# A change to a kernel

A Trainium2 kernel in raw Bass. Each change is traced through the code before it is run; then its result is given, and at the end why.

## The inputs

From the reference program:

~~~python
D_MODEL = 1024
BATCH = 1
SEQ = 2048
DEPTH = 1
CTX_LEN = 256
GRID_W = 64
D_MIX = D_MODEL
HEAD_DIM = 64
D_POOL = D_MIX // 4
D_RWKV = (D_MIX - D_POOL) // 2
D_HGRN = D_MIX - D_POOL - D_RWKV
POOL_WINDOWS = (2, 4, 8, 16)
N_POOL_GROUPS = len(POOL_WINDOWS)
POOL_GROUP = D_POOL // N_POOL_GROUPS
H_RWKV = D_RWKV // HEAD_DIM
H_HGRN = D_HGRN // HEAD_DIM
LORA_W = 64
LORA_A = 64
N_DIR = 2
HGRN_CHUNK = 32
D_RWKV_IN = 3 * D_RWKV + N_DIR * (LORA_W + LORA_A)
D_IN = D_POOL + D_RWKV_IN + 2 * D_HGRN + N_DIR * D_HGRN + D_MIX
ALPHA = float((2 * DEPTH) ** 0.25)
BETA = float((8 * DEPTH) ** -0.25)
LN_EPS = 1e-5
GN_EPS = 64e-5
RMS_EPS = 1e-6
DEPTH_2 = 2
INNER = D_MODEL
A_WIDTH = INNER // 2
B_WIDTH = INNER - A_WIDTH
B_HEADS = B_WIDTH // HEAD_DIM
B_KV_HEADS = B_HEADS // 4
KV_WIDTH = B_KV_HEADS * HEAD_DIM
CONV_WIDTH = 31
Q_BLOCK = 128
ROPE_THETA = 10000.0
C_WIDTH = INNER // 2
C_GROUPS = 4
C_GROUP_DIM = C_WIDTH // C_GROUPS
D_WIDTH = INNER - C_WIDTH
NA_ROWS = 8
def setup_inputs(seed=0):
    out = dict(first_inputs(seed))
    for name, value in second_inputs(seed + 1).items():
        if name != "x":
            out[name + "_2"] = value
    return out
def setup_inputs(seed=0):
    import zlib
    import numpy as np
    out = dict(_drawn_inputs(seed))
    spreads = {}
    factors = {'ctx': 3.826,
     'c_ctx': 3.764,
     'mod_b': 3.835,
     'pool_scale': 4.452,
     'rwkv_w_up': 3.406,
     'rwkv_a0': 8.0,
     'rwkv_gn_g': 7.727,
     'rwkv_gn_b': 8.0,
     'hgrn_norm_g': 7.279,
     'ln_b': 2.872,
     'ctx_2': 4.484,
     'ab_b_ada_2': 8.0,
     'ab_norm_g_2': 8.0,
     'ab_conv_b_2': 8.0,
     'ab_ln_g_2': 8.0,
     'ab_ln_b_2': 8.0,
     'ab_q_norm_g_2': 8.0,
     'ab_k_norm_g_2': 8.0,
     'cd_b_ada_2': 8.0,
     'cd_norm_g_2': 6.981,
     'cd_rpb_2': 8.0}
    for name, (base, spread) in spreads.items():
        noise = np.random.default_rng([zlib.crc32(name.encode()), seed]).standard_normal(out[name].shape)
        drawn = base * np.exp(spread * noise) if base else spread * noise
        out[name] = jnp.asarray(drawn.astype(out[name].dtype))
    for name, factor in factors.items():
        out[name] = (out[name] * factor).astype(out[name].dtype)
    return out
~~~

## The kernel

This version passes the check below. Parts that the changes do not touch are left out, as marked.

~~~python
from contextlib import ExitStack
import numpy as np
import concourse.bass as bass
from concourse import mybir
from concourse.alu_op_type import AluOpType as ALU
F32 = mybir.dt.float32
F32R = mybir.dt.float32r
ACT = mybir.ActivationFunctionType
AX = mybir.AxisListType.X
ds = bass.ds
P = 128
D = 1024
# ... lines 13 to 17 left out
HD = 64
# ... lines 19 to 121 left out
def project_rwkv(nc, s, hT, wv, out, chunks_lat, first_part, row0, shift, w0, w_up, a0, a_up, k_k, k_a, r_k, head_ones, seg, R, E, bonusT, saved):
    W = 2 * P
    NI = MT_R * CH // 2
    ITEMS = [divmod(i, CH // 2) for i in range(NI)]
    TILES = [row0 + 9, row0 + 10] + [row0 + x for m in range(MT_R) for x in (m, 3 + m, 6 + m)]
# ... lines 127 to 130 left out
    CHUNKS = chunks_lat + [(SEQ, CTX)]
# ... lines 132 to 162 left out
    side = [s.ctx.enter_context(nc.psum_tensor(f"{s.name}_side{x}", [P, NT], F32)) for x in range(3)]
# ... lines 164 to 171 left out
    with nc.Block() as block:
# ... lines 173 to 350 left out
        def _(dve):
# ... lines 352 to 400 left out
            def main(i):
# ... lines 402 to 428 left out
                for d in range(2):
                    dve.wait_ge(exps, 2 * i + d + 1)
                    dve.wait_ge(step, aa)
                    at = HD - 1 if d == 0 else 0
# ... lines 433 to 466 left out
def norm_project(nc, name, x_lat, x_ctx, mod, gain, w, out, groups, ident, eps, later=(), conv=None, rwkv=None):
    NLAT, NCTX = SEQ // P, CTX // P
    TILES = [(x_lat, n, 0, n * P) for n in range(NLAT)] + [(x_ctx, n, 1, SEQ + n * P) for n in range(NCTX)]
    N = len(TILES)
    MC = 384
# ... lines 472 to 474 left out
    HK = KT // 2
    CHUNKS = [(c * NT, NT) for c in range(SEQ // NT)] + [(SEQ, CTX)]
    with ExitStack() as ctx:
# ... lines 478 to 505 left out
        with ExitStack() as ctx1:
# ... lines 507 to 526 left out
            ps = [ctx1.enter_context(nc.psum_tensor(f"{name}n_tr{u}", [P, KT, P], F32)) for u in range(2)]
            if later:
# ... lines 529 to 533 left out
                mp = [ctx1.enter_context(nc.psum_tensor(f"{name}n_mod{u}", [P, NT], F32)) for u in range(2)]
# ... lines 535 to 544 left out
            with nc.Block() as block:
                @block.sync
                def _(sp):
                    def load_x(t):
                        src, n, _, _ = TILES[t]
                        if t >= NX:
                            sp.wait_ge(xn_full, t - NX + 1)
                        sp.dma_start(x[t % NX][:], src[n * P:(n + 1) * P, :]).then_inc(x_full[t % NX], 16)
# ... lines 553 to 592 left out
                def _(pe):
                    def piece(q):
# ... lines 595 to 597 left out
                        for x in (2 * q, 2 * q + 1):
                            pe.wait_ge(mw_full[x % 3], (x // 3 + 1) * 16)
                            for k in range(HK):
                                mm = nc.tensor.matmul(mp[q % 2][QUARTERS[k], 0:n], cond_act[:, l, x % 2 * HK + k, :], mw[x % 3][:, k, 0:n],
                                                      start=(x % 2 == 0), stop=(x % 2 == 1))
                            mm.then_inc(mw_free, 1)
                    def early(j):
# ... lines 605 to 612 left out
                        for k in range(h * KT // SHARES, (h + 1) * KT // SHARES):
                            mm = split_product(nc, e_ps[e][c % 2][:, 0:cnt], [a[:, k, :] for a in w_part[e]],
                                               [a[:, k, t0:t0 + cnt] for a in hT], k == 0, k == KT - 1)
                        if h == SHARES - 1:
                            mm.then_inc(e_full[e], 1)
# ... lines 618 to 637 left out
                def _(act):
# ... lines 639 to 651 left out
                    def load_x(t):
                        src, n, _, _ = TILES[t]
                        act.wait_ge(xn_full, t - NX + 1)
                        act.dma_start(x[t % NX][:], src[n * P:(n + 1) * P, :]).then_inc(x_full[t % NX], 16)
# ... lines 656 to 700 left out
                    if later:
                        early_store((N - LAG - 4) // 4)
                        for c in range((N - LAG - 4 + 3) // 4, PER_TILE):
                            early_out(c)
                            if c == PER_TILE - 1:
                                act.wait_ge(w_full[1], 16)
                                nc.scalar.copy(w_part[0][0][:], w_next).then_inc(w_high, 1)
                            early_store(c)
                        act.wait_ge(e_out[0], 16 * PER_TILE)
                    else:
                        for c in range((N - LAG - 2 + 3) // 4, PER_TILE):
                            early_out(c)
                            if c == PER_TILE - 1:
                                act.wait_ge(w_full[0], 32)
                                nc.scalar.copy(w_part[0][0][:], w_sb[0][:]).then_inc(w_high, 1)
# ... lines 716 to 719 left out
                def _(pool):
# ... lines 721 to 731 left out
                    for t in range(N):
                        to = slice(TILES[t][3], TILES[t][3] + P)
# ... lines 734 to 737 left out
                        split_high(nc.gpsimd, hT[0][:, :, to], hf[t % 2][:]).then_inc(high_ready, 1)
                        pool.wait_ge(high_ready, t + 1)
                        split_low(nc.gpsimd, hT[1][:, :, to], hf[t % 2][:], hT[0][:, :, to]).then_inc(split, 1)
# ... lines 741 to 745 left out
                def _(dve):
# ... lines 747 to 786 left out
                    def half(t):
                        dve.wait_ge(tr_full, t + 1)
                        if t >= 2:
                            dve.wait_ge(split, t - 1)
                        r = TILES[t][2]
                        for k in range(KT // 2, KT):
                            e = nc.vector.tensor_scalar(hf[t % 2][:, k, :], ps[t % 2][:, k, :], fac[:, r, k:k + 1], mv[:, r, 0, k:k + 1],
                                                        ALU.mult, ALU.add)
                        e.then_inc(h_part, 1)
# ... lines 796 to 808 left out
                    for t in range(N):
# ... lines 810 to 812 left out
                        if t and gain is not None:
                            half(t - 1)
# ... lines 815 to 818 left out
                    if gain is not None:
                        half(N - 1)
# ... lines 821 to 842 left out
        if conv:
            conv_w, conv_b, conv_out = conv
            K, R, HALF = conv_w.shape[0], conv_w.shape[0] // 2, SEQ // 2
            PARTS = [[(0, HALF, 0, HALF + R, R, 0)], [(HALF, HALF, HALF - R, SEQ, 0, 0), (SEQ, CTX, SEQ, CTX, R, HALF + 2 * R)]]
            SPAN = [HALF, HALF + 2 * R + CTX]
            PADS = [[(0, R)], [(HALF + R, HALF + 3 * R), (HALF + 3 * R + CTX, HALF + 4 * R + CTX)]]
            GROUPS = [(t, half) for t in range(4) for half in range(2)]
# ... lines 850 to 855 left out
            wt, cb = s.sb("wt", [P, 4, K]), s.sb("cb", [P, 4])
            taps_in, val_in, gate_in = s.sem("taps_in"), s.sems("val_in", 2), s.sem("gate_in")
            padded, gated, tap_done, conv_ready, conv_stored = s.sem("padded"), s.sem("gated"), s.sem("tap_done"), s.sem("conv_ready"), s.sems("conv_stored", 2)
            LOADS = [sum(len(PARTS[half]) for i, (_, half) in enumerate(GROUPS[:n]) if i % 2 == n % 2) for n in range(len(GROUPS) + 2)]
            GATES = [sum(len(PARTS[half]) for _, half in GROUPS[:n]) for n in range(len(GROUPS) + 1)]
            TAPS = [(K + 1) * n for n in range(len(GROUPS) + 1)]
        with nc.Block() as block:
            @block.sync
            def _(sp):
                def load_group(i):
                    t, half = GROUPS[i]
# ... lines 867 to 872 left out
                    for _, _, lo, hi, at, base in PARTS[half]:
                        n = hi - lo if base == 0 else hi
                        sp.dma_start(cu[i % 2][:, base + at:base + at + n], out[t * P:(t + 1) * P, lo:lo + n]).then_inc(val_in[i % 2], 16)
                        sp.dma_start(cg[:, base + at:base + at + n], out[(4 + t) * P:(5 + t) * P, lo:lo + n]).then_inc(gate_in, 16)
                def keep_taps(i):
                    t, half = GROUPS[i]
                    sp.wait_ge(tap_done, TAPS[i + 1])
                    for t0, n, _, _, _, base in PARTS[half]:
                        at = base
                        sp.dma_start(conv_out[t * P:(t + 1) * P, t0:t0 + n], cy[i % 2][:, at:at + n]).then_inc(conv_stored[i % 2], 16)
                for n in range(EARLY + 2, M):
# ... lines 884 to 886 left out
                    if conv and n == EARLY + 2:
                        for t in range(4):
                            sp.dma_start(wt[:, t, :], conv_w[:, t * P:(t + 1) * P].rearrange("k p -> p k"), allow_slow_non_contiguous=True).then_inc(taps_in, 16)
# ... lines 890 to 911 left out
            def _(pe):
                for n in range(EARLY, M):
                    pe.wait_ge(w_split, n + 1)
                    for c, (t0, cnt) in chunks(n):
                        if uses(n, c):
                            pe.wait_ge(b_free[c], uses(n, c))
                        for k in range(KT):
                            mm = split_product(nc, ps[c][:, 0:cnt], [a[:, k, :] for a in w_part[n % 2]], [a[:, k, t0:t0 + cnt] for a in hT],
                                               k == 0, k == KT - 1)
                        mm.then_inc(b_full[c], 1)
            def copy_out(eng, copy, n, mine):
                if n >= EARLY + 2:
                    eng.wait_ge(o_out[n % 2], (n - EARLY) // 2 * 16)
                for c, (t0, cnt) in chunks(n):
                    if c in mine:
                        eng.wait_ge(b_full[c], uses(n, c) + 1)
                        copy(o[n % 2][:, t0:t0 + cnt], ps[c][:, 0:cnt]).then_inc(b_free[c], 1)
            @block.vector
            def _(dve):
                def convolve(i):
                    t, half = GROUPS[i]
# ... lines 933 to 935 left out
                    for lo, hi in PADS[half]:
# ... lines 937 to 940 left out
                    for _, _, lo, hi, at, base in PARTS[half]:
                        n = hi - lo if base == 0 else hi
                        a = slice(base + at, base + at + n)
# ... lines 944 to 948 left out
                    for k in range(K):
                        src, dst = u[:, k:k + SPAN[half]], (cz if k % 2 else y)[:, 0:SPAN[half]]
                        if k == 0:
                            x = nc.vector.tensor_scalar(dst, src, wt[:, t, 0:1], cb[:, t:t + 1], ALU.mult, ALU.add)
                        elif k == 1:
                            dve.wait_ge(tap_done, TAPS[i])
                            x = nc.vector.tensor_scalar(dst, src, wt[:, t, 1:2], None, ALU.mult)
                        else:
                            dve.wait_ge(tap_done, TAPS[i] + k - 1)
                            x = nc.vector.scalar_tensor_tensor(dst, src, wt[:, t, k:k + 1], dst, ALU.mult, ALU.add)
# ... lines 959 to 963 left out
                    nc.vector.tensor_tensor(y[:, 0:SPAN[half]], y[:, 0:SPAN[half]], cz[:, 0:SPAN[half]], ALU.add).then_inc(tap_done, 1)
# ... lines 965 to 984 left out
            def _(act):
                def store_chunk(k):
                    n, c = divmod(k, 5)
# ... lines 988 to 990 left out
                def cast_weights(n):
# ... lines 992 to 994 left out
                    nc.scalar.copy(w_part[n % 2][0][:], w_sb[n % 2][:]).then_inc(w_high, 1)
                if conv:
                    cast_weights(EARLY + 1)
                for k in range(5 * EARLY, 5 * M if conv else 0):
                    n, c = divmod(k, 5)
# ... lines 1000 to 1010 left out
                for n in range(EARLY, 0 if conv else M):
                    copy_out(act, nc.scalar.copy, n, (1, 3))
# ... lines 1013 to 1020 left out
def out_project(nc, name, yT, zT, w, parts, kind, gain, bias):
# ... lines 1022 to 1024 left out
    with ExitStack() as ctx:
        s = Scope(nc, ctx, name)
        w_sb = s.sb("w", [P, KT, D])
        w_part = [s.sb(f"w_{part}", [P, KT, D], F32R) for part in ("high", "low")]
        m_part = [[s.sb(f"m{u}_{part}", [P, KT, P], F32R) for part in ("high", "low")] for u in range(2)]
# ... lines 1030 to 1054 left out
        with nc.Block() as block:
# ... lines 1056 to 1083 left out
            def _(act):
# ... lines 1085 to 1088 left out
                for k in range(KT):
                    act.wait_ge(w_full[k], 16)
                    nc.scalar.copy(w_part[0][:, k, :], w_sb[:, k, :]).then_inc(w_high, 1)
# ... lines 1092 to 1105 left out
            def _(pe):
                def products(u, k):
                    for h in range(2):
                        mm = split_product(nc, ps[2 * u + h][:], [a[:, k, :] for a in m_part[u]],
                                           [a[:, k, h * NT:(h + 1) * NT] for a in w_part], k == 0, k == KT - 1)
                    return mm
                for u in range(2):
                    pe.wait_ge(m_split, u + 1)
                    for k in range(KT):
                        if u == 0:
                            pe.wait_ge(w_split, k + 1)
                        mm = products(u, k)
                    mm.then_inc(y_full, 1)
                with pe.Fori(0, N // 2 - 1) as i:
                    for u in range(2):
                        pe.wait_ge(m_split, i * 2 + u + 3)
                        pe.wait_ge(res_ready, i * 2 + u + 1)
                        for k in range(KT):
                            mm = products(u, k)
                        mm.then_inc(y_full, 1)
# ... lines 1126 to 1191 left out
class Pooling:
    ROWS, W = SEQ // HD, HD
# ... lines 1194 to 1221 left out
    def vector(self, dve):
# ... lines 1223 to 1229 left out
        for t in range(2):
# ... lines 1231 to 1233 left out
            for dst, src, lo, hi, r in ((self.a1, self.u[t], 1, WP, (-1, 0)), (self.a2, self.a1, 2, WP - 1, (-1, 1)),
                                        (self.a4, self.a2, 4, WP - 3, (-2, 2)), (a8, self.a4, 8, WP - 7, (-4, 4)))[0:2 + 2 * t]:
                link(self.nc.vector.tensor_tensor(dst[:, :, lo:hi], src[:, :, lo + r[0]:hi + r[0]], src[:, :, lo + r[1]:hi + r[1]], ALU.add))
# ... lines 1237 to 1262 left out
MT_R = D_R // P
# ... lines 1264 to 1269 left out
    return ncx - 1 - (c - nl) if c >= nl else ncx + nl - 1 - c
def rwkv_scan(nc, R, E, masks, levels, eye, ident, YR):
    C = HD
    NG = MT_R
    NU = 2 * NG
    NCX, NLT = CTX // P, SEQ // P
    NS = NCX + NLT
    LV = 6
    NI = NG * (LV - 1)
    X_I, X_AL, X_RH, X_KB, X_V = 0, 1, 2, 3, 5
    K_AL, K_E, K_V, K_M, K_AT, K_S0, K_Z, K_W0 = 0, 1, 3, 5, 9, 10, 11, 12
    K_N = 13
# ... lines 1282 to 1288 stand in the diff
        X = [[s.sb(f"X{b}{u}", [P, 6, P]) for u in range(NU)] for b in range(3)]
        XE = [s.sb(f"XE{b}", [P, 2, P]) for b in range(2)]
        TK = [[s.sb(f"TK{b}{g}", [P, K_N, 2, P]) for g in range(NG)] for b in range(2)]
        W = [[s.sb(f"W{b}{g}", [P, 2, 2, P]) for g in range(NG)] for b in range(2)]
        XA = [s.sb(f"XA{g}", [P, 2, 2, HD]) for g in range(NG)]
        PQ = [s.sb(f"PQ{g}", [P, 2, 2, 2, HD]) for g in range(NG)]
        GY = s.sb("GY", [P, NG, 8, HD])
        Y = [s.sb(f"Y{b}", [P, NG, 4, HD]) for b in range(2)]
        S = [s.sb(f"S{a}", [P, NG, 2, HD]) for a in range(2)]
        mk = s.sb("mk", [P, 2, 6, C])
        lv = s.sb("lv", [P, LV, 2, 2, P])
        ey = s.sb("ey", [P, P])
        idn = s.sb("idn", [P, P])
        e = s.sb("e", [P, NU, 2 * CH])
        inv = [ctx.enter_context(nc.psum_tensor(f"rsc_inv{x}", [P, 2, NT], F32)) for x in range(2)]
        db = ctx.enter_context(nc.psum_tensor("rsc_db", [P, 2, NT], F32))
# ... lines 1305 to 1309 left out
        z_full, z_taken, n_full, n_taken, w_ready = (s.sem(n) for n in ("z_full", "z_taken", "n_full", "n_taken", "w_ready"))
        x12_full, x12_ready, pq_full, pq_ready, gy_full, gy_ready = (
            s.sem(n) for n in ("x12_full", "x12_ready", "pq_full", "pq_ready", "gy_full", "gy_ready"))
        st_full, st_ready, y_full, y_ready, y_out = s.sem("st_full"), s.sem("st_ready"), s.sem("y_full"), s.sem("y_ready"), s.sems("y_out", 2)
        def item(i):
            n, j = divmod(i, NI)
            lev, g = divmod(j, NG)
            return n, lev + 1, g
        def taken(i):
            return i // NI * (NI - NG) + min(i % NI, NI - NG)
        def emitted(n):
# ... lines 1321 to 1326 stand in the diff
            return other(t) if u == 0 else t
        def pair(tk, rows, h, u, a, b, v=0):
            both = tk[rows, :, :, :].rearrange("p a u (h t) -> p (a u h) t", h=2)
            x, y = 4 * a + 2 * u + h, 4 * b + 2 * (1 - u if v else u) + h
            return both[:, x:y + 1:y - x, :]
        def alpha_rho(x, h, u, cp):
            flat = x[HEADS[h], :, :].rearrange("p a t -> p (a t)")
            if u % 2:
                return x[HEADS[h], X_AL:X_RH + 1, CHUNKS[cp]]
            if cp == 0:
                return flat[:, X_AL * P + C:X_AL * P + 3 * C].rearrange("p (a t) -> p a t", a=2)
            return flat[:, X_AL * P:X_AL * P + 6 * C].rearrange("p (a t) -> p a t", a=2)[:, :, 0:C]
        with nc.Block() as block:
            @block.sync
            def _(sp):
                def load(n, u):
                    m, d = divmod(u, 2)
                    x, b = X[n % 3][u], n % 3
                    if n < NCX:
                        src = R[NS - 1 - n if d else NLT + n, m, d]
                    else:
                        src = R[NLT - 1 - (n - NCX) if d else n - NCX, m, d]
                    if d:
                        sp.dma_start(x[:, X_AL:X_RH + 1, :], src[:, 0:2, :]).then_inc(x_in[b][u], 16)
                    else:
                        sp.dma_start(x[:, X_RH, :], src[:, 1, :]).then_inc(x_in[b][u], 16)
                        for t in CHUNKS:
                            sp.dma_start(x[:, X_AL, other(t)], src[:, 0, t]).then_inc(x_in[b][u], 16)
                    keys = x[:, X_KB:X_KB + 2, :].rearrange("p a (c t) -> p (a c) t", c=2)
                    sp.dma_start(keys[:, 1:3, :], src[:, 2, :].rearrange("p (c t) -> p c t", c=2)).then_inc(x_in[b][u], 16)
                    sp.dma_start(keys[:, 0:4:3, :], src[:, 3, :].rearrange("p (c t) -> p c t", c=2)).then_inc(x_in[b][u], 16)
                    sp.dma_start(x[:, X_V, :], src[:, 4, :]).then_inc(x_in[b][u], 16)
                for u in range(2):
                    load(0, u)
                for dst, src in ((e, E), (ey, eye), (idn, ident), (mk, masks), (lv, levels)):
                    sp.dma_start(dst[:], src).then_inc(const_in, 16)
# ... lines 1363 to 1367 left out
                for n in range(NS):
                    if n + 3 < NS:
                        for u in range(NU):
                            if u % 2 == 0:
                                sp.wait_ge(pq_ready, NG * n + u // 2 + 1)
# ... lines 1373 to 1382 left out
            def _(pool):
                def scaled(n, u):
# ... lines 1385 to 1392 left out
                    nc.gpsimd.tensor_tensor(XE[u % 2][:], x[:, X_KB:X_KB + 2, :], ends.unsqueeze(2).broadcast_to([P, 2, P]), ALU.mult).then_inc(xe_ready, 1)
                def start_of(n, u):
                    g, d = u // 2, u % 2
                    pool.wait_ge(m4_done, n * NU + u + 1)
                    tk = TK[n % 2][g]
                    nc.gpsimd.tensor_tensor(W[n % 2][g][:, d, :, :], tk[:, K_S0:K_AT - 1:-1, d, :], ey[:].unsqueeze(1).broadcast_to([P, 2, P]),
# ... lines 1399 to 1409 left out
            def _(pe):
                def mm(out, l, r, start=True, stop=True):
                    return nc.tensor.matmul(out, l, r, start=start, stop=stop)
                def turned(n, u):
                    f = n * NU + u
                    x, to = X[n % 3][u], front_banks(f)
                    pe.wait_ge(xe_ready, f + 1)
                    if f >= NU:
                        pe.wait_ge(m4_done, f)
                    elif f >= 4:
                        pe.wait_ge(m4_done, f - 1)
                    for j, src in enumerate((x[:, X_AL, :], XE[u % 2][:, 0, :], XE[u % 2][:, 1, :], x[:, X_V, :])):
                        t = nc.tensor.transpose(to[:, 0, j * P:(j + 1) * P], src, idn[:])
                    t.then_inc(tl_full, 1)
                def grams(n, u):
                    f = n * NU + u
# ... lines 1426 to 1433 stand in the diff
                    for cp, h in LANES:
                        be, al = slice(C, P) if cp == 0 else slice(0, C), rows_of(u % 2, CHUNKS[cp])
                        last = mm(to[al, h, 5 * C:6 * C], x[HEADS[h], X_KB + cp, be], x[HEADS[h], X_AL, al])
                    last.then_inc(gram_full, 1)
                def asked(i):
                    n, lev, g = item(i)
                    tk, wt, d = TK[n % 2][g], W[n % 2][g], inv[i % 2]
                    if lev == 1:
                        pe.wait_ge(start_ready, n * NU + 2 * g + 2)
                        pe.wait_ge(tl_done, n * NU + 2 * g + 2)
                    else:
                        pe.wait_ge(w_ready, i - NG + 1)
# ... lines 1446 to 1450 left out
                    for h in range(2):
                        for u in range(2):
                            for cp, t in enumerate(CHUNKS):
                                z = other(t)
                                last = mm(d[rows_of(u, t), u, HEADS[h]], tk[z, K_M + 2 * cp, u, HEADS[h]], wt[z, u, 1, HEADS[h]])
                    if lev == 1:
                        for h in range(2):
                            for u in range(2):
                                for cp, t in enumerate(CHUNKS):
                                    last = mm(d[rows_of(u, t), 1 - u, P + h * HD:P + (h + 1) * HD], tk[t, K_M + 2 * cp, u, HEADS[h]], tk[t, K_V + cp, u, HEADS[h]])
                    last.then_inc(z_full, 1)
                def grown(i):
                    n, lev, g = item(i)
                    tk, wt, d = TK[n % 2][g], W[n % 2][g], inv[i % 2]
                    pe.wait_ge(z_taken, i + 1)
                    for h in range(2):
                        for u in range(2):
                            for z in CHUNKS:
                                at = u * P + h * HD
                                last = mm(d[z, 0, at:at + HD], tk[z, K_Z, u, HEADS[h]], wt[z, u, 0, HEADS[h]])
                    last.then_inc(n_full, 1)
# ... lines 1472 to 1480 stand in the diff
                    for h in range(2):
# ... lines 1482 to 1488 stand in the diff
                    pe.wait_ge(x12_ready, n * NG + g + 1)
# ... lines 1490 to 1505 stand in the diff
                        pe.wait_ge(gy_ready, n * NG + NG)
                        if n:
                            pe.wait_ge(st_ready, 2 * n)
                    else:
                        pe.wait_ge(st_ready, 2 * n + 1)
                    for g in range(NG):
                        for u in range(2):
                            cp = x if u == 0 else 1 - x
                            for q in HEADS:
                                at = g * P + u * HD
                                last = mm(db[q, 0, at:at + HD], PQ[g][q, u, cp, 0, :], S[x][q, g, u, :])
                    last.then_inc(st_full, 1)
# ... lines 1518 to 1521 left out
                    for g in range(NG):
                        for u in range(2):
                            cp = x if u == 0 else 1 - x
                            for q in HEADS:
                                at = g * P + u * HD
                                last = mm(db[q, 1, at:at + HD], S[x][q, g, u, :], PQ[g][q, u, cp, 1, :])
                    last.then_inc(y_full, 1)
                pe.wait_ge(const_in, 16 * 5)
                pe.wait_ge(zeroed, 1)
                for u in range(0, NU, 2):
                    turned(0, u)
                    turned(0, u + 1)
                    grams(0, u)
                    grams(0, u + 1)
                for n in range(NS + 1):
                    for j in range(NI):
                        i = n * NI + j
                        if n < NS:
                            asked(i)
# ... lines 1541 to 1550 stand in the diff
                            (turned, grams)[part](n + 1, u)
            @block.scalar
            def _(act):
                def turned(n, u):
                    f = n * NU + u
                    act.wait_ge(tl_full, f + 1)
                    tk, to = TK[n % 2][u // 2], front_banks(f)[:, 0, :].rearrange("p (a t) -> p a t", a=4)
                    nc.scalar.copy(tk[:, K_AL:K_V + 1, u % 2, :], to)
                    nc.scalar.copy(tk[CHUNKS[1], K_V + 1, u % 2, :], to[CHUNKS[1], 3, :]).then_inc(tl_done, 1)
                def asked(i):
                    n, lev, g = item(i)
                    act.wait_ge(z_full, i + 1)
                    k = 2 if lev == 1 else 1
                    nc.scalar.copy(TK[n % 2][g][:, K_Z:K_Z + k, :, :].rearrange("p a u t -> p u a t"),
# ... lines 1565 to 1571 stand in the diff
                        last = nc.scalar.mul(TK[n % 2][g][z, K_V + cp, :, :].rearrange("p u (h k) -> p u h k", h=2), made[z, :, :, 1, :], -1.0)
# ... lines 1573 to 1579 stand in the diff
                for n in range(NS + 1):
# ... lines 1581 to 1588 stand in the diff
            def _(dve):
                def grams(n, u):
                    f = n * NU + u
                    dve.wait_ge(gram_full, f + 1)
                    dst = TK[n % 2][u // 2][:, K_M:K_M + 6, u % 2, :].rearrange("p a (h t) -> p h a t", h=2)
                    src = front_banks(f)[:, :, 0:6 * C].rearrange("p h (a t) -> p h a t", a=6)
                    nc.vector.tensor_tensor(dst, src, mk[:, u % 2, :, :].unsqueeze(1).broadcast_to([P, 2, 6, C]), ALU.mult).then_inc(m4_done, 1)
                def grown(i):
                    n, lev, g = item(i)
                    dve.wait_ge(n_full, i + 1)
                    wt = W[n % 2][g]
                    new = inv[i % 2][:, 0, 0:2 * P].rearrange("p (u t) -> p u t", u=2)
                    made = nc.vector.copy_predicated(wt[:, :, 0, :], lv[:, lev, :, 0, :].bitcast(mybir.dt.uint32), new)
                    if lev == LV - 1:
                        made.then_inc(w_ready, 1)
                        return
                    made.then_inc(n_taken, 1)
                    dve.wait_ge(n_taken, taken(i + 1))
                    nc.vector.transpose(wt[:, 0, 1, :], wt[:, 0, 0, :])
                    for t in CHUNKS:
                        last = nc.vector.transpose(wt[other(t), 1, 1, :], wt[t, 1, 0, :])
                    last.then_inc(w_ready, 1)
# ... lines 1611 to 1617 stand in the diff
                def state(n, x):
                    dve.wait_ge(st_full, 2 * n + x + 1)
                    dve.wait_ge(gy_ready, n * NG + NG)
                    sums, ys = (db[:, b, 0:NG * P].rearrange("p (g u k) -> p g u k", g=NG, u=2) for b in range(2))
                    gs = GY[:, :, 0::6, :] if x == 0 else GY[:, :, 4:1:-2, :]
                    nc.vector.tensor_tensor(S[1 - x][:], sums, gs, ALU.add).then_inc(st_ready, 1)
                    if n < NCX:
                        return
                    dve.wait_ge(y_full, 2 * emitted(n) + x + 1)
                    if x == 0 and emitted(n) >= 2:
                        dve.wait_ge(y_out[n % 2], 32 * (emitted(n) // 2))
                    to = Y[n % 2][:, :, 0::3, :] if x == 0 else Y[n % 2][:, :, 1:3, :]
                    gy = GY[:, :, 1::6, :] if x == 0 else GY[:, :, 5:2:-2, :]
                    nc.vector.tensor_tensor(to, ys, gy, ALU.add).then_inc(y_ready, 1)
                dve.wait_ge(const_in, 16 * 5)
                for u in range(NU):
                    grams(0, u)
                for n in range(NS + 1):
                    for j in range(NI):
# ... lines 1637 to 1644 stand in the diff
                            grams(n + 1, (j - FRONTS_AT) // 2)
def hgrn(nc, PT, q0, i0, z0, masks, ident, head_ones, YH):
    LV = 6
    HALF = SEQ // 2
    NLT, NCX = SEQ // P, CTX // P
    HU = HALF // P
    PHASES = [(m, d) for m in range(MT_R) for d in range(2)]
    NP = len(PHASES)
    WALK = [sorted(range(CH), key=lambda c: step_of(d, c)) for d in range(2)]
    NU = NP * CH
    ORDER = ((0, 1), (1, 0))
    LEAD, NK = 3, 5
    PAIRS = LV // 2
    MC = 2 * PAIRS * HD
    REGIONS = (slice(0, HALF), slice(HALF, SEQ), slice(SEQ, T))
    BLOCKS = [T >> (j + 1) for j in range(LV - 1)]
    STARTS = [sum(BLOCKS[:j]) for j in range(LV)]
    with ExitStack() as ctx:
# ... lines 1663 to 1668 left out
        LVL = [s.sb(f"lv{u}", [P, LV, HALF]) for u in range(2)]
        mk, idn = s.sb("mk", [P, 2, MC]), s.sb("idn", [P, P])
        ones = s.sb("ones", [P, P])
        KI = [s.sb(f"KI{u}", [P, 3, P]) for u in range(NK)]
        PR = [s.sb(f"P{u}", [P, 2, MC]) for u in range(2)]
        S = [s.sb(f"S{u}", [P, HD]) for u in range(6)]
        Y = [s.sb(f"Y{u}", [P, HALF]) for u in range(2)]
        sc = [ctx.enter_context(nc.psum_tensor(f"hg_sc{u}", [P, 2, NT], F32)) for u in range(2)]
        yb = ctx.enter_context(nc.psum_tensor("hg_yb", [P, 2, NT], F32))
        tb = [ctx.enter_context(nc.psum_tensor(f"hg_tb{u}", [P, NT], F32)) for u in range(2)]
# ... lines 1679 to 1701 left out
        def unit(g):
            p, n = divmod(g, CH)
            m, d = PHASES[p]
            return p, n, m, d, WALK[d][n]
        def latents(g):
            p, n = divmod(g, CH)
# ... lines 1708 to 1714 left out
        with nc.Block() as block:
# ... lines 1716 to 1747 left out
            def _(act):
# ... lines 1749 to 1753 left out
                def keep_keys(p):
                    if p >= 2 and PHASES[p][1]:
                        act.wait_ge(same_added, 2 * PHASES[p][0])
                    elif p >= 2:
# ... lines 1758 to 1763 left out
                def level(p, w, j):
# ... lines 1765 to 1775 left out
                    nc.scalar.copy(early, keys).then_inc(k_level[w], 1)
                    act.wait_ge(q_step[w], (LV + 1) * p + j + 1)
                    nc.scalar.copy(late, asks).then_inc(q_level[w], 1)
                def turned(g):
# ... lines 1780 to 1783 left out
                    nc.scalar.copy(KI[g % NK][:].rearrange("p a t -> p (a t)"), tb[g % 2][:, 0:3 * P]).then_inc(t_evac, 1)
                def keep(g):
# ... lines 1786 to 1791 left out
                    nc.scalar.copy(Y[w][:, t:t + P].rearrange("p (a t) -> p a t", a=2), yb[:, :, 0:HD]).then_inc(y_kept, 1)
# ... lines 1793 to 1801 left out
                for g in range(NU):
                    p, n = divmod(g, CH)
# ... lines 1804 to 1819 left out
            def _(dve):
# ... lines 1821 to 1859 left out
                def state(g, i):
                    p, n, m, d, c = unit(g)
                    at = 2 * c + ORDER[d][i]
# ... lines 1863 to 1868 left out
                    else:
                        dve.wait_ge(states, 2 * g + i)
                        x = nc.vector.scalar_tensor_tensor(new[:], S[(2 * g + i) % 6][:], ec[p % 2][:, at:at + 1], kv, ALU.mult, ALU.add)
# ... lines 1872 to 1917 left out
                for g in range(NU):
                    p, n = divmod(g, CH)
# ... lines 1920 to 1953 left out
            def _(pe):
                def turn(g):
# ... lines 1956 to 1966 left out
                    for a in range(2):
                        chunk = slice(c * P + a * HD, c * P + (a + 1) * HD)
                        for x in range(2):
                            last = nc.tensor.matmul(tb[g % 2][x * HD:(x + 1) * HD, (1 + a) * P:(2 + a) * P], v[m % 2][:, chunk], idn[:], start=True, stop=True)
                    last.then_inc(t_prod, 1)
                def front(g):
# ... lines 1973 to 1977 left out
                    for a in range(2):
                        for h in range(2):
                            ra, rh = slice(a * HD, (a + 1) * HD), slice(h * HD, (h + 1) * HD)
                            last = nc.tensor.matmul(sc[g % 2][rh, a, MC:MC + HD], KI[g % NK][ra, 0, rh], KI[g % NK][ra, 1 + a, rh], start=True, stop=True)
                    if c < NLT:
# ... lines 1983 to 1986 left out
                        for j in range(LV):
                            for h in range(2):
                                for a in range(2):
# ... lines 1990 to 1992 left out
                                    last = nc.tensor.matmul(sc[g % 2][side(a, j), h, spot(a, j)], LVL[w][rh, j, tl], LVL[w][rh, j, tl], start=True, stop=True)
                    last.then_inc(sc_prod, 1)
                def asked(g):
# ... lines 1996 to 2001 left out
                    elif d:
                        pe.wait_ge(same_evac, 4 * (m + 1))
                    elif m:
# ... lines 2005 to 2010 left out
                def back(g):
                    p, n, m, d, c = unit(g)
                    pe.wait_ge(pr_ready, latents(g + 1))
                    for i in range(PAIRS):
                        for a in range(2):
                            for h in range(2):
                                rh = slice(h * HD, (h + 1) * HD)
                                last = nc.tensor.matmul(yb[rh, a, 0:HD], KI[g % NK][:, 1 + a, rh], PR[g % 2][:, h, spot(a, 2 * i)],
                                                        start=False, stop=(i + 1 == PAIRS))
                    last.then_inc(y_prod, 1)
                def same(p, i):
# ... lines 2022 to 2028 left out
                    for h in range(2):
                        rh = slice(h * HD, (h + 1) * HD)
                        last = nc.tensor.matmul(yb[rh, i % 2, :], ones[:, rh], k[p % 2][:, i * NT:(i + 1) * NT], start=True, stop=True)
                    last.then_inc(same_prod, 1)
# ... lines 2033 to 2048 left out
def head_norm(nc, name, items, mean_ones, gather, spread, rope=None, before=None, later=None):
    with ExitStack() as ctx:
        s = Scope(nc, ctx, name)
        WMAX = max(it["w"] for it in items)
        NI, SLOTS, W, NG = len(items), 3, SEQ // 8, 8
        a, b = ([s.sb(f"{n}{u}", [P, WMAX]) for u in range(SLOTS)] for n in "ab")
        p = [s.sb(f"p{u}", [P, WMAX]) for u in range(SLOTS if any(it["plus"] is not None for it in items) else 0)]
        gains = []
        for it in items:
            if not any(it["gain"] is x for x in gains):
                gains.append(it["gain"])
        which = [next(j for j, x in enumerate(gains) if x is it["gain"]) for it in items]
        gr = [s.sb(f"gr{j}", [P, P]) for j in range(len(gains))]
        sg = [s.sb(f"sg{j}", [P, NG, P]) for j in range(len(gains))]
# ... lines 2063 to 2065 left out
        ga, sp_ = s.sb("ga", [P, NG, P]), s.sb("sp", [P, NG, P])
# ... lines 2067 to 2070 left out
        bank = [banks[0:4], banks[4:8]]
        first = before[0](nc, ctx, *before[1], banks[4:8])
        MC = 384
# ... lines 2074 to 2086 left out
        NCONST = 3 + sum(P // x.shape[0] for x in gains) + sum(it["bias"] is not None for it in items) + (3 if rope else 0)
# ... lines 2088 to 2093 left out
        with nc.Block() as block:
            @block.sync
            def _(sp):
# ... lines 2097 to 2105 left out
                for dst, src in ((mo, mean_ones), (ga, gather), (sp_, spread)):
                    sp.dma_start(dst[:], src).then_inc(const_in, 16)
                for j, x in enumerate(gains):
# ... lines 2109 to 2115 left out
                if rope:
                    for dst, src in ((cs[:, 0, :], rope[0]), (cs[:, 1, :], rope[1]), (sw[:], rope[2])):
                        sp.dma_start(dst, src).then_inc(const_in, 16)
# ... lines 2119 to 2212 left out
            def _(pe):
# ... lines 2214 to 2250 left out
                pe.wait_ge(folded, len(gains))
                for n in range(NI + 1):
# ... lines 2253 to 2261 left out
                    if 0 <= q < len(PIECES):
                        pe.wait_ge(act_ready, 1)
                        pe.wait_ge(mw_full[q], 32)
                        for k in range(KT):
                            mm = nc.tensor.matmul(mp[q][QUARTERS[k % 4], 0:MC], cond_act[:, k, :], mw[q][:, k, :], start=(k < 4), stop=(k >= KT - 4))
                        mm.then_inc(mod_sum, 1)
# ... lines 2268 to 2288 left out
    CHUNKS = [(c * NT, NT) for c in range(4)] + [(SEQ, CTX)]
# ... lines 2290 to 2393 left out
class StackedSplit:
# ... lines 2395 to 2406 left out
    def split(self, nc, pool, h, pair, u, slot_used):
        pool.wait_ge(self.raw_full, (h + 1) * 64)
        pool.wait_ge(slot_used, pair)
# ... lines 2410 to 2416 left out
        pool.wait_ge(self.ready[u], pair + 1)
# ... lines 2418 to 2421 left out
def attention(nc, QK, VT, ident, tops, yT, row0):
    NK = T // P
    SC = HD ** -0.5
    BLOCKS = [(kv, pair, c * NT, NT, range(NK)) for kv in range(2) for pair in range(2) for c in range(SEQ // NT)]
# ... lines 2426 to 2429 left out
    TILES = [sum(len(x[4]) for x in BLOCKS[:b]) for b in range(NB + 1)]
# ... lines 2431 to 2441 left out
    NBUF = 5
    HIGH, LOW = (slice(0, HD), slice(HD, P)), (slice(HD, P), slice(0, HD))
# ... lines 2444 to 2454 left out
        for n, part in enumerate(parts if b + 1 < NB else ()):
# ... lines 2456 to 2460 left out
    with ExitStack() as ctx:
# ... lines 2462 to 2479 left out
        sc = [ctx.enter_context(nc.psum_tensor(f"at_sc{u}", [P, 2, NT], F32)) for u in range(2)]
# ... lines 2481 to 2497 left out
        with nc.Block() as block:
            @block.sync
            def _(sp):
                def load_q(b):
# ... lines 2502 to 2504 left out
                    for h in range(2):
                        r = ((kv * 2 + pair) * 2 + h) * HD
                        for half in range(2):
                            sp.dma_start(qr[b % 2][half * HD:(half + 1) * HD, h, 0:n], QK[r:r + HD, q0:q0 + n]).then_inc(q_in[b % 2], 16)
                def load_k(kv):
                    r = 8 * HD + kv * HD
                    for half in range(2):
                        sp.dma_start(kr[kv][half * HD:(half + 1) * HD, :], QK[r:r + HD, :]).then_inc(k_in[kv], 16)
# ... lines 2513 to 3348 left out
        first, last = -small[:, 0].T, -small[:, 0]
# ... lines 3350 to 3397 left out
~~~

## The check

Each version is built for the chip and then run in the instruction-level simulator with its race detector on. The run must end, and the outputs must be finite and agree with the reference within bounds. A version can fail by a data race, a semaphore race, a deadlock, NaN or inf, wrong values, a read of memory that it has not written, or a refusal by the build. The simulator fills memory that was never written with NaN and refuses most reads of bytes that still belong to an earlier tile.

## Change 1, to the kernel above

~~~diff
--- before.py
+++ after.py
@@ -1282,7 +1282,8 @@
     HEADS = [slice(h * HD, (h + 1) * HD) for h in range(2)]
     CHUNKS = [slice(c * C, (c + 1) * C) for c in range(2)]
     LANES = [(cp, h) for h in range(2) for cp in range(2)]
-    FIRST_HALF, SECOND_HALF = 3 * NG, 3 * NG + 1
+    SOLVED_AT, MOVES_AT, GAINS_AT = ([3 * g + 2 * part for g in range(NG)] for part in range(3))
+    FIRST_HALF, SECOND_HALF = 4 * NG, 4 * NG + 1
     FRONTS_AT = 3
     with ExitStack() as ctx:
         s = Scope(nc, ctx, "rsc")
@@ -1321,6 +1322,8 @@
             return max(0, n - NCX)
         def front_banks(f):
             return (inv[0], inv[1], db, gram, db, gram)[f] if f < NU else gram
+        def half(g):
+            return g % 2 * 2 * P
         def other(t):
             return slice(C, P) if t.start == 0 else slice(0, C)
         def rows_of(u, t):
@@ -1426,8 +1429,9 @@
                     x, to = X[n % 3][u], front_banks(f)
                     pe.wait_ge(tl_done, f + 1)
                     for cp in range(2):
-                        for h in range(2):
-                            mm(to[:, h, cp * P:(cp + 1) * P], x[HEADS[h], X_KB + cp, :], alpha_rho(x, h, u, cp))
+                        for half in CHUNKS:
+                            for h in range(2):
+                                mm(to[half, h, cp * P:(cp + 1) * P], x[HEADS[h], X_KB + cp, half], alpha_rho(x, h, u, cp))
                     for cp, h in LANES:
                         be = slice(C, P) if cp == 0 else slice(0, C)
                         mm(to[other(CHUNKS[cp]), h, 4 * C:5 * C], x[HEADS[h], X_AL, rows_of(u % 2, CHUNKS[cp])], x[HEADS[h], X_KB + cp, be])
@@ -1472,9 +1476,9 @@
                 def solved(n, g):
                     tk, wt = TK[n % 2][g], W[n % 2][g]
                     pe.wait_ge(w_ready, n * NI + NI - NG + g + 1)
-                    if g:
-                        pe.wait_ge(gy_ready, n * NG + g)
-                    elif n:
+                    if g >= 2:
+                        pe.wait_ge(gy_ready, n * NG + g - 1)
+                    elif g == 0 and n:
                         pe.wait_ge(st_ready, 2 * n)
                         if emitted(n):
                             pe.wait_ge(y_ready, 2 * emitted(n))
@@ -1482,7 +1486,7 @@
                         for u in range(2):
                             for t in CHUNKS:
                                 z = rows_of(u, t)
-                                last = mm(db[other(t), u, h * P:(h + 1) * P], wt[z, u, 0, HEADS[h]], pair(tk, z, h, u, K_AL, K_W0, 1))
+                                last = mm(db[other(t), u, half(g) + h * P:half(g) + (h + 1) * P], wt[z, u, 0, HEADS[h]], pair(tk, z, h, u, K_AL, K_W0, 1))
                     last.then_inc(x12_full, 1)
                 def moves(n, g):
                     tk = TK[n % 2][g]
@@ -1490,16 +1494,16 @@
                     for u in range(2):
                         for cp, h in LANES:
                             z = other(CHUNKS[cp])
-                            last = mm(db[HEADS[h], cp, u * P:(u + 1) * P], XA[g][z, u, h, :], pair(tk, z, h, u, K_E + cp, K_M + 1 + 2 * cp))
+                            last = mm(db[HEADS[h], cp, half(g) + u * P:half(g) + (u + 1) * P], XA[g][z, u, h, :], pair(tk, z, h, u, K_E + cp, K_M + 1 + 2 * cp))
                     last.then_inc(pq_full, 1)
                 def gains(n, g):
                     tk = TK[n % 2][g]
                     pe.wait_ge(pq_ready, n * NG + g + 1)
                     for u in range(2):
                         for cp, h in LANES:
-                            mm(db[HEADS[h], cp, u * P:u * P + HD], tk[:, K_E + cp, u, HEADS[h]], tk[:, K_V + cp, u, HEADS[h]])
+                            mm(db[HEADS[h], cp, half(g) + u * P:half(g) + u * P + HD], tk[:, K_E + cp, u, HEADS[h]], tk[:, K_V + cp, u, HEADS[h]])
                         for cp, h in LANES:
-                            last = mm(db[HEADS[h], cp, u * P + HD:(u + 1) * P], tk[:, K_V + cp, u, HEADS[h]], tk[:, K_M + 1 + 2 * cp, u, HEADS[h]])
+                            last = mm(db[HEADS[h], cp, half(g) + u * P + HD:half(g) + (u + 1) * P], tk[:, K_V + cp, u, HEADS[h]], tk[:, K_M + 1 + 2 * cp, u, HEADS[h]])
                     last.then_inc(gy_full, 1)
                 def state(n, x):
                     if x == 0:
@@ -1541,10 +1545,13 @@
                         if 1 <= i <= NS * NI:
                             grown(i - 1)
                         if n:
-                            g, part = divmod(j, 3)
-                            if j < FIRST_HALF:
-                                (solved, moves, gains)[part](n - 1, g)
-                            elif j <= SECOND_HALF:
+                            if j in SOLVED_AT:
+                                solved(n - 1, SOLVED_AT.index(j))
+                            elif j in MOVES_AT:
+                                moves(n - 1, MOVES_AT.index(j))
+                            elif j in GAINS_AT:
+                                gains(n - 1, GAINS_AT.index(j))
+                            elif FIRST_HALF <= j <= SECOND_HALF:
                                 state(n - 1, j - FIRST_HALF)
                         if j >= FRONTS_AT and n + 1 < NS:
                             u, part = divmod(j - FRONTS_AT, 2)
@@ -1565,7 +1572,7 @@
                                    inv[i % 2][:, :, 0:k * P].rearrange("p u (a t) -> p u a t", a=k)).then_inc(z_taken, 1)
                 def solved(n, g):
                     act.wait_ge(x12_full, n * NG + g + 1)
-                    made = db[:, :, 0:2 * P].rearrange("p u (h a k) -> p u h a k", h=2, a=2)
+                    made = db[:, :, half(g):half(g) + 2 * P].rearrange("p u (h a k) -> p u h a k", h=2, a=2)
                     nc.scalar.mul(XA[g][:], made[:, :, :, 0, :], -1.0)
                     for cp, t in enumerate(CHUNKS):
                         z = other(t)
@@ -1573,7 +1580,7 @@
                     last.then_inc(x12_ready, 1)
                 def gains(n, g):
                     act.wait_ge(gy_full, n * NG + g + 1)
-                    nc.scalar.copy(GY[:, g, :, :].rearrange("p (c x) k -> p c (x k)", c=2), db[:, :, 0:2 * P]).then_inc(gy_ready, 1)
+                    nc.scalar.copy(GY[:, g, :, :].rearrange("p (c x) k -> p c (x k)", c=2), db[:, :, half(g):half(g) + 2 * P]).then_inc(gy_ready, 1)
                 act.wait_ge(const_in, 16 * 5)
                 for u in range(NU):
                     turned(0, u)
@@ -1581,8 +1588,10 @@
                     for j in range(NI):
                         if n < NS:
                             asked(n * NI + j)
-                        if n and j < FIRST_HALF and j % 3 != 1:
-                            (solved, None, gains)[j % 3](n - 1, j // 3)
+                        if n and j in SOLVED_AT:
+                            solved(n - 1, SOLVED_AT.index(j))
+                        elif n and j in GAINS_AT:
+                            gains(n - 1, GAINS_AT.index(j))
                         if j >= FRONTS_AT and n + 1 < NS and (j - FRONTS_AT) % 2 == 0:
                             turned(n + 1, (j - FRONTS_AT) // 2)
             @block.vector
@@ -1611,7 +1620,7 @@
                 def moves(n, g):
                     dve.wait_ge(pq_full, n * NG + g + 1)
                     for u in range(2):
-                        src = db[:, :, u * P:(u + 1) * P].rearrange("p c (a t) -> p c a t", a=2)
+                        src = db[:, :, half(g) + u * P:half(g) + (u + 1) * P].rearrange("p c (a t) -> p c a t", a=2)
                         plus = X[n % 3][2 * g + u][:, X_I:X_RH + 1:X_RH - X_I, :].rearrange("p a (c t) -> p c a t", c=2)
                         last = nc.vector.tensor_tensor(PQ[g][:, u, :, :, :], src, plus, ALU.add)
                     last.then_inc(pq_ready, 1)
@@ -1637,8 +1646,8 @@
                         i = n * NI + j
                         if 1 <= i <= NS * NI:
                             grown(i - 1)
-                        if n and j < FIRST_HALF and j % 3 == 1:
-                            moves(n - 1, j // 3)
+                        if n and j in MOVES_AT:
+                            moves(n - 1, MOVES_AT.index(j))
                         elif n and FIRST_HALF <= j <= SECOND_HALF:
                             state(n - 1, j - FIRST_HALF)
                         if j >= FRONTS_AT and n + 1 < NS and (j - FRONTS_AT) % 2:
~~~

### Trace

1. Hunks in order.
 - Constants: SOLVED_AT, MOVES_AT and GAINS_AT are added; FIRST_HALF and SECOND_HALF move; FRONTS_AT stays 3.
 - A helper `half(g)` gives a column offset in `db`.
 - PE `grams`: each KB product is split into two 64-row outputs.
 - PE `solved`: its waits on `gy_ready` change and its output goes to columns `half(g)`.
 - PE `moves` and `gains`: outputs go to columns `half(g)` of `db`.
 - PE loop: dispatch goes by the three lists.
 - ACT `solved` and `gains`: reads are shifted by `half(g)`; the ACT loop dispatches by lists.
 - DVE `moves`: its read is shifted; the DVE loop dispatches by MOVES_AT.

2. Numbers. D_RWKV = (1024-256)//2 = 384, so MT_R = NG = 3, NU = 6, and NI = 3*5 = 15. SOLVED_AT = [0,3,6], MOVES_AT = [2,5,8], GAINS_AT = [4,7,10]. These are disjoint. FIRST_HALF = 12 and SECOND_HALF = 13, both below 15. Fronts run at j = 3..14, with `turned(n+1,u)` at j = 3+2u and `grams` at j = 4+2u. NS = 2+16 = 18.

3. Does `for half in CHUNKS` hide the helper? It binds a local inside PE `grams`, which never calls `half(g)`. `solved`, `moves` and `gains` are separate functions and see the outer helper. No shadowing fault.

4. The `grams` split: stationary `x[HEADS[h], X_KB + cp, half]` has 64 columns and gives 64 output partitions starting at 0 or 64, with N = 128. The union equals the old 128-row product. Each h, that is each row group, has its own bank `to[:, h, ...]`, and every matmul has start and stop set, so nothing accumulates. The values are unchanged.

5. Bounds: `half(g)` is 0, 256, 0. The widest column is 256+256 = 512 = NT, so each output stays in one bank. Both halves lie in the same 2 KiB bank.

6. Slot reuse in `db`. `solved(n,2)` reuses half 0 and waits `gy_ready >= 3n+1`, which is the evacuation of group 0. `solved(n,1)` has no such wait, but `solved(n,0)` ahead of it on PE waited for `st_ready` and `y_ready` of the preceding step. The bytes of the slots are protected.

7. What of the bank rather than the bytes? At j = 2 PE issues `moves(n-1,0)`, and DVE then reads `db[:, :, half(g) + u * P:...]` at columns 0:256 of both banks. At j = 3 PE runs `solved(n-1,1)`, writing columns 256:512 of the same banks. Is `pq_ready` awaited first? Only `gains(n-1,0)` at j = 4 waits for it. `asked` at j = 3 (item level 2, group 0) waits `w_ready >= i-NG+1`, the item of j = 0, which DVE finishes before its `moves`. `grown` at j = 3 waits on `z_taken`, from ACT. Some lines of `asked` are left out. No printed wait orders PE's write after DVE's read. The Trainium skill's PSUM page says that two engines on one bank and quadrant collide even at disjoint columns. The same holds at j = 4: `gains(n-1,0)` writes columns 0:256 while ACT may still read `solved(n-1,1)` in 256:512, since `x12_ready` for group 1 is awaited only at j = 5. The old `elif`/`if g` wait on `gy_ready` kept groups apart. This is a bank conflict.

8. The TK buffers: `TK[n % 2][g]` has two copies, so steps n-1 and n+1 share one. Formerly `gains(n-1,g)` sat at j = 3g+2, that is 2, 5, 8, while `turned(n+1,2g)` comes at j = 3, 7, 11, always later. Now gains sit at 4, 7, 10. For group 0, `turned(n+1,0)` at j = 3 comes before `gains(n-1,0)` at j = 4.

9. Run n = 1. PE at j = 3: `asked`, `grown`, `solved(0,1)`, then `turned(2,0)`, whose transposes end in `t.then_inc(tl_full, 1)`. PE at j = 4: `asked`, `grown`, then `gains(0,0)`, which waits `pq_ready >= 1` and reads `tk[:, K_E + cp, u, HEADS[h]]` and `tk[:, K_V + cp, u, HEADS[h]]` of TK[0][0].
 ACT at j = 3: `asked`, `solved(0,1)`, then `turned(2,0)`: `act.wait_ge(tl_full, f + 1)` with f = 12, then `nc.scalar.copy(tk[:, K_AL:K_V + 1, u % 2, :], to)` into TK[2%2][0] = TK[0][0], entries 0..3 of u = 0. Those include K_E (1, 2) and K_V (3). A second copy writes half of entry 4.

10. Does anything order the read before that write? ACT's wait is on `tl_full`, incremented by a PE instruction issued before `gains(0,0)`. ACT's own `gains(0,0)`, which waits `gy_full`, now follows at j = 4, so ACT's former protection is lost. In the other direction, `gains` waits only `pq_ready`, from DVE `moves(0,0)`, not `tl_done`; PE's wait on `tl_done` for f = 12 is in `grams(2,0)`, after `gains`. Could the intervening `asked` or `grown` at j = 4 force an order? `grown` waits `z_taken` for item j = 3, which ACT increments in `asked` at j = 3, before `turned(2,0)`. `asked` at j = 4 waits on DVE's `w_ready`. Neither covers ACT's copy. So read and write of the same SBUF bytes are unordered. If the copy lands first, `gains` uses keys and values of step 2 for step 0, which is also wrong.

11. Other groups: group 1 has ACT `gains` at j = 7 ahead of `turned(n+1,2)` at j = 7 in the same pass; group 2 has j = 10 before 11. Both are ordered by `gy_full`. DVE `grams(n+1,0)` writes K_M entries after `gram_full`, which PE raises after `gains(n-1,0)`, so those entries are ordered.

12. Deadlock: ACT, PE and DVE dispatch matching j values, and PE `gains` at j = 4 needs DVE `moves` at j = 2, which needs only `pq_full` from PE at j = 2. No cycle shows in the printed waits.

13. Weighing: unordered pairs appear at n = 1: those on the shared `db` banks (step 7), and the TK[0][0] overwrite by `turned(2,0)` against `gains(0,0)` (step 10). The second is a plain byte overlap that holds for every n from 1 to 16. Wrong values would follow from it, but a race detector should meet the unordered access first. The forecast is a data race.

Verdict before the run: it fails with a data race (chance of passing: 4 in 100).

### Result

The version failed with a data race.

~~~text
PsumBankConflict: PSUM bank conflict (core 0): PE WRITE(rsc_db) and the earlier DVE READ(rsc_db) both use PSUM bank 4, partitions 64-95, and nothing orders them: the earlier instruction is DVE instruction #1376 and engine PE is only synchronized with DVE instructions through #1371.
Prior Instruction I-23125 : DVE TensorTensor out=[dt.float32@rsc_PQ0_set+256:[[512, 128], [1, 256]]] in=[dt.float32@rsc_db_set+128:[[1024, 128], [512, 2], [1, 128]], dt.float32@rsc_X01_set:[[768, 128], [64, 2], [256, 2], [1, 64]]] op=AluOpType.add  update:S[rsc_pq_ready]++1
Current Instruction I-11591 :  PE Matmult wait:S[rsc_w_ready]>=14 out=[dt.float32@rsc_db_set+65792:[[1024, 64], [1, 128]]] in=[dt.float32@rsc_TK01_set+212992:[[3328, 64], [3200, 2], [1, 64]], dt.float32@rsc_W01_set+32768:[[512, 64], [1, 64]]] start_tensor_calc=True stop_tensor_calc=True tile_size=(64, 64) tile_position=(64, 64) 
~~~

## Trying a fix

Step 7 found the reported fault: PE's `solved(0, 1)` at offset 65792 (row 64, column 256) shares bank 4, partitions 64-95, with DVE #1376 of `moves(0, 0)`, while PE knows DVE only through #1371. Steps 9 and 10 found the second fault. Repair: bank waits before each crossing access; `gains` of group 0 at j = 3.

~~~diff
--- before.py
+++ after.py
@@ -1283,5 +1283,5 @@
     CHUNKS = [slice(c * C, (c + 1) * C) for c in range(2)]
     LANES = [(cp, h) for h in range(2) for cp in range(2)]
-    SOLVED_AT, MOVES_AT, GAINS_AT = ([3 * g + 2 * part for g in range(NG)] for part in range(3))
+    SOLVED_AT, MOVES_AT, GAINS_AT = ([max(0, 3 * g + 2 * part - 1) for g in range(NG)] for part in range(3))
     FIRST_HALF, SECOND_HALF = 4 * NG, 4 * NG + 1
     FRONTS_AT = 3
@@ -1477,4 +1477,6 @@
                     tk, wt = TK[n % 2][g], W[n % 2][g]
                     pe.wait_ge(w_ready, n * NI + NI - NG + g + 1)
+                    if g:
+                        pe.wait_ge(pq_ready, n * NG + g)
                     if g >= 2:
                         pe.wait_ge(gy_ready, n * NG + g - 1)
@@ -1492,4 +1494,6 @@
                     tk = TK[n % 2][g]
                     pe.wait_ge(x12_ready, n * NG + g + 1)
+                    if g:
+                        pe.wait_ge(gy_ready, n * NG + g)
                     for u in range(2):
                         for cp, h in LANES:
@@ -1500,4 +1504,6 @@
                     tk = TK[n % 2][g]
                     pe.wait_ge(pq_ready, n * NG + g + 1)
+                    if g + 1 < NG:
+                        pe.wait_ge(x12_ready, n * NG + g + 2)
                     for u in range(2):
                         for cp, h in LANES:
~~~

The lists become 0, 2, 5; 1, 4, 7; and 3, 6, 9, in the same interleaved order. Each PE write to `db` now waits for the DVE or ACT read before it, and ACT runs `gains` of group 0 before `turned(n + 1, 0)`. Every awaited increment belongs to an earlier j, so no cycle appears. The remaining risk is a left-out wait that depends on the old positions, or a fault in the split `grams`; both seem small. Chance of passing: 87 in 100.

The patched version passed the check.

The pass confirms that the bank waits and the new positions work together. It tests neither alone, and it does not show that the `TK` overwrite was a fault before; the split in `grams` is part of what passed. The patched version was not run on a chip. It cures the fault and keeps the interleaved order, but gives up overlapping `db` accesses between groups. "Every awaited increment belongs to an earlier j" holds for the added waits, but not for every wait: ACT's `gy_full` wait is met in the same j.

## Why change 1 failed

The rule goes by PSUM bank and 32-partition quadrant, not by column. It stands in the message and on the Trainium skill's PSUM page, which reports PE writes against VectorE reads colliding at disjoint columns too, mostly with wrong data for the reader.

Before the change, `pe.wait_ge(gy_ready, n * NG + g)` in `solved` finished one group's reads of `db` before the next group's first write.

The second fault needs another rule: a buffer's last reader must be ordered before its refill. Formerly `gains` of group 0 stood at j = 2, ahead of `turned(n + 1, 0)` at j = 3.

The trace in hindsight. Steps 7, 9 and 10 hold: step 7 decides the reported fault, and steps 9 and 10 find a second one that the run stopped short of.

Step 6 overstates: "waited for `st_ready` and `y_ready` of the preceding step". The wait sits under `elif g == 0 and n:`, so n = 0 has neither, and `y_ready` is awaited only where `emitted(n)` is nonzero, n from 3 on.

The second fault follows from the printed lines, but no run showed it. The patched version lacks it: gains sit at 3, 6, 9, and at j = 3 ACT takes `gains` with its `gy_full` wait before `turned`. Step 7's further pair, `gains` of group 0 against ACT's read for `solved` of group 1, was not shown by a run either; the added `x12_ready` wait orders it.

To carry over. When a change gives two groups separate columns of one PSUM tensor and drops the wait between them, check whether the columns share a bank and quadrant, and which wait still orders any two accesses there by different engines, reads and writes alike. When work moves to a later slot, check it against the slot where its double buffer is refilled.
